# A change to a kernel

A Trainium2 kernel in Tile. Each change is traced through the code before it is run; then its result is given, and at the end why.

## The inputs

From the reference program:

~~~python
D_MODEL = 1024
BATCH = 1
SEQ = 256
DEPTH = 1
HEAD_DIM = 64
MEM_LEN = 256
NORM_EPS = 1e-6
NEG = -1e30
SCALE = HEAD_DIM ** -0.5
A_HEADS = 4
A_CONFIGS = ((128, 1), (512, 4), (2048, 16))
B_HEADS = 4
SB_BLOCK = 128
C_HEADS = 4
C_KV_HEADS = 2
C_WINDOW = 128
D_HEADS = 4
MOBA_BLOCK = 256
MOBA_TOPK = 3
MOBA_QCHUNK = 16
BAND_BLOCK = 128
REL_BUCKETS = 32
REL_MAX_DIST = 2048
A_BIAS_LO = 0
C_BIAS_LO = A_HEADS
D_BIAS_LO = A_HEADS + C_HEADS
REL_HEADS = A_HEADS + C_HEADS + D_HEADS
X_HEADS = 4
X_HEAD_DIM = 64
X_W = X_HEADS * X_HEAD_DIM
X_SCALE = X_HEAD_DIM ** -0.5
D_FF = 4 * D_MODEL
A_W = A_HEADS * HEAD_DIM
B_W = B_HEADS * HEAD_DIM
C_QW = C_HEADS * HEAD_DIM
C_KVW = C_KV_HEADS * HEAD_DIM
D_W = D_HEADS * HEAD_DIM
IN_WIDTH = 3 * A_W + 3 * B_W + C_QW + 2 * C_KVW + 3 * D_W
MIX_WIDTH = A_W + B_W + C_QW + D_W
kernel_name = "hybrid_dilated_stickbreak_swa_moba_block"
_drawn_inputs = setup_inputs
def setup_inputs(seed: int = 0) -> dict:
    key = jax.random.key(seed)
    ks = jax.random.split(key, 17)
    f32 = jnp.float32
    def nrm(k, shape, scale):
        return jax.random.normal(k, shape, f32) * scale
    def gain(k, shape):
        return 1.0 + 0.02 * jax.random.normal(k, shape, f32)
    return {
        "x": nrm(ks[0], (BATCH, SEQ, D_MODEL), 1.0),
        "mem": nrm(ks[1], (BATCH, MEM_LEN, D_MODEL), 1.0),
        "rel_table": nrm(ks[2], (REL_BUCKETS, REL_HEADS), 0.5),
        "g_mix": gain(ks[3], (DEPTH, D_MODEL)),
        "w_in": nrm(ks[4], (DEPTH, D_MODEL, IN_WIDTH), D_MODEL ** -0.5),
        "g_group": gain(ks[5], (DEPTH, MIX_WIDTH)),
        "sinks": nrm(ks[6], (DEPTH, C_HEADS), 0.5),
        "w_out": nrm(ks[7], (DEPTH, MIX_WIDTH, D_MODEL), MIX_WIDTH ** -0.5),
        "g_cross": gain(ks[8], (DEPTH, D_MODEL)),
        "g_mem": gain(ks[9], (DEPTH, D_MODEL)),
        "w_xq": nrm(ks[10], (DEPTH, D_MODEL, X_W), D_MODEL ** -0.5),
        "w_xkv": nrm(ks[11], (DEPTH, D_MODEL, 2 * X_W), D_MODEL ** -0.5),
        "w_xo": nrm(ks[12], (DEPTH, X_W, D_MODEL), X_W ** -0.5),
        "g_mlp": gain(ks[13], (DEPTH, D_MODEL)),
        "w_up": nrm(ks[14], (DEPTH, D_MODEL, D_FF), D_MODEL ** -0.5),
        "w_down": nrm(ks[15], (DEPTH, D_FF, D_MODEL), D_FF ** -0.5),
        "g_final": gain(ks[16], (D_MODEL,)),
    }
def setup_inputs(seed=0):
    import zlib
    import numpy as np
    out = dict(_drawn_inputs(seed))
    spreads = {}
    factors = {'g_group': 3.573,
     'sinks': 8.0,
     'g_cross': 8.0,
     'g_mem': 8.0,
     'g_mlp': 9.764,
     'g_final': 8.136}
    for name, (base, spread) in spreads.items():
        noise = np.random.default_rng([zlib.crc32(name.encode()), seed]).standard_normal(out[name].shape)
        drawn = base * np.exp(spread * noise) if base else spread * noise
        out[name] = __import__('jax').numpy.asarray(drawn.astype(out[name].dtype))
    for name, factor in factors.items():
        out[name] = (out[name] * factor).astype(out[name].dtype)
    return out
~~~

## The kernel

This version passes the check below.

~~~python
import math
from contextlib import ExitStack
import numpy as np
import concourse.bass as bass
import concourse.tile as tile
from concourse import mybir
from concourse.masks import make_identity
from concourse._compat import with_exitstack
F32 = mybir.dt.float32
F32R = mybir.dt.float32r
BF16 = mybir.dt.bfloat16
AF = mybir.ActivationFunctionType
ALU = mybir.AluOpType
PSUM = bass.MemoryType.PSUM
P = 128
S = 256
D = 1024
KB = D // P
FF = 4096
E = 64
EPS = 1e-6
RAW = 4
SPL = 15
MLP_RANK = 20.0
LEAD = 0.6
NPRE = 1
WARM = 30
FRONT = 20.0
EARLY = 1.0
NUDGE = 0.5
LAST = 2
SPLIT = 640
LASTC = 768
BIG = 1e30
KINDS = "FSSSMSSSSMSSSSFF"
STRIP = 384
NROW = 13
def _constants():
    d = np.arange(STRIP) - 127
    n = np.maximum(d, 0)
    nf = np.maximum(n, 1).astype(np.float32)
    large = 16 + (np.log(nf / np.float32(16)) / np.float32(math.log(2048 / 16)) * np.float32(16)).astype(np.int32)
    bucket = np.where(n < 16, n, np.minimum(large, 31))
    onehot = np.zeros((32, STRIP), np.float32)
    cols = np.arange(STRIP)[d >= 0]
    onehot[bucket[cols], cols] = -1.0
    cnt = ((d >= 0) & (d <= 128)).astype(np.int64) + ((d >= 0) & (d % 4 == 0)) + ((d >= 0) & (d % 16 == 0))
    mask = np.zeros((NROW, STRIP), np.float32)
    mask[0:4] = np.where(cnt > 0, -np.log(np.maximum(cnt, 1)), BIG)
    mask[4:8] = np.where((d >= 0) & (d < 128), 0.0, BIG)
    mask[8:12] = np.where(d >= 0, 0.0, BIG)
    mask[12] = np.where(d > 0, 0.0, BIG)
    return onehot, mask
class Buf:
    def __init__(self, plan, pool, shape, dtype, tag, bufs=1):
        self.pool, self.shape, self.dtype, self.tag, self.bufs = pool, list(shape), dtype, tag, bufs
        self.real = None
        self.parts = {}
        self.left = 0
        self.slot = None
        self.seq = plan.made.get(tag, 0)
        plan.made[tag] = self.seq + 1
        plan.slots.setdefault(tag, [0.0] * bufs)
    @property
    def t(self):
        if self.real is None:
            self.real = self.pool.tile(self.shape, self.dtype, tag=self.tag, name=f"{self.tag}_{self.seq}", bufs=self.bufs)
        return self.real
    def __getitem__(self, idx):
        return self.t[idx]
class Plan:
    CROSS = 0.2
    FIFO = ("raw", "w")
    DMA = 0.95
    FIRST = {"DMA": 1.7, "PE": 1.1, "ACT": 0.6, "DVE": 0.6, "POOL": 0.6}
    REFILL = 1.1
    SLACK = {"DVE": 0.3, "ACT": 0.4, "PE": 0.15}
    IDLE = 50.0
    def __init__(self):
        self.ops, self.made, self.slots = [], {}, {}
        self.fixed, self.boost, self.nudge = None, 0.0, 0.0
    def add(self, eng, cost, fn, r=(), w=(), alt=None):
        op = {"i": len(self.ops), "eng": eng, "cost": cost, "fn": fn, "pre": set(), "suc": [], "fixed": self.fixed, "boost": self.boost, "nudge": self.nudge, "alt": alt, "bufs": []}
        for keys, writes in ((r, False), (w, True)):
            for key in keys:
                buf, part = key if isinstance(key, tuple) else (key, None)
                if buf not in op["bufs"]:
                    op["bufs"].append(buf)
                for p, (last, readers) in buf.parts.items():
                    if part is None or p is None or p == part:
                        if last is not None:
                            op["pre"].add(last)
                        if writes:
                            op["pre"].update(readers)
        for keys, writes in ((r, False), (w, True)):
            for key in keys:
                buf, part = key if isinstance(key, tuple) else (key, None)
                if writes:
                    if part is None:
                        buf.parts.clear()
                    buf.parts[part] = (op["i"], [])
                else:
                    buf.parts.setdefault(part, (None, []))[1].append(op["i"])
        op["pre"].discard(op["i"])
        for buf in op["bufs"]:
            buf.left += 1
        for p in op["pre"]:
            self.ops[p]["suc"].append(op["i"])
        self.ops.append(op)
        return op
    def gap(self, a, eng):
        if a["eng"] == "DMA":
            return self.DMA
        return 0.0 if a["eng"] == eng else self.CROSS
    def arrange(self):
        ops = self.ops
        for op in reversed(ops):
            op["level"] = op["cost"] + op["boost"] + max((self.gap(op, ops[s]["eng"]) + ops[s]["level"] for s in op["suc"]), default=0)
        for op in ops:
            op["rank"] = 1e6 if op["eng"] == "DMA" else (op["level"] if op["fixed"] is None else op["fixed"]) + op["nudge"]
        free = dict(self.FIRST)
        able = {eng: [] for eng in free}
        wait = {op["i"]: len(op["pre"]) for op in ops}
        nexts = {tag: 0 for tag in self.made}
        order = []
        def enable(op):
            for eng in [op["eng"]] + ([op["alt"][0]] if op["alt"] else []):
                able[eng].append(op)
        def price(op, eng):
            return op["cost"] if eng == op["eng"] else op["alt"][1]
        def start(op, eng):
            at = free[eng]
            for p in op["pre"]:
                at = max(at, ops[p]["end"] + self.gap(ops[p], eng))
            taken = {}
            for buf in op["bufs"]:
                if buf.slot is None:
                    slots, n = sorted(self.slots[buf.tag]), taken.get(buf.tag, 0)
                    taken[buf.tag] = n + 1
                    if len(slots) <= n or buf.tag in self.FIFO and nexts[buf.tag] + n != buf.seq:
                        return None
                    at = max(at, slots[n] + (self.REFILL if eng == "DMA" and slots[n] else 0.0))
            return at
        for op in ops:
            if not op["pre"]:
                enable(op)
        while len(order) < len(ops):
            best = None
            for eng, cand in able.items():
                found = [(at, op) for op in cand for at in (start(op, eng),) if at is not None]
                if found:
                    t = min(at for at, _ in found)
                    slack = self.SLACK.get(eng, 1e-9)
                    at, op = max((x for x in found if x[0] <= t + slack),
                                 key=lambda x: (x[1]["rank"] - self.IDLE * (x[0] - t), -x[1]["i"]))
                    if best is None or (at, at + price(op, eng)) < best[:2]:
                        best = (at, at + price(op, eng), eng, op)
            assert best is not None, [o["eng"] for c in able.values() for o in c]
            at, end, eng, op = best
            for cand in able.values():
                if op in cand:
                    cand.remove(op)
            free[eng] = end
            op["at"], op["end"] = at, end
            if eng != op["eng"]:
                op["eng"], op["cost"], op["fn"] = op["alt"]
            order.append(op)
            for buf in op["bufs"]:
                if buf.slot is None:
                    buf.slot = True
                    self.slots[buf.tag].remove(min(self.slots[buf.tag]))
                    nexts[buf.tag] += 1
                buf.left -= 1
                if not buf.left:
                    self.slots[buf.tag].append(end + self.CROSS)
            for s in op["suc"]:
                wait[s] -= 1
                if not wait[s]:
                    enable(ops[s])
        return sorted(order, key=lambda op: op["at"])
    def issue(self):
        for op in self.arrange():
            if op["fn"] is not None:
                op["fn"]()
@with_exitstack
def trunk(ctx: ExitStack, tc: tile.TileContext, a: dict, out: bass.AP):
    nc = tc.nc
    ET = mybir.EngineType
    ctx.enter_context(tc.manual_schedule(engines={ET.PE, ET.Activation, ET.DVE, ET.Pool, ET.SP}))
    sb = ctx.enter_context(tc.tile_pool(name="sb", bufs=1))
    ps = ctx.enter_context(tc.tile_pool(name="ps", bufs=1, space=PSUM))
    dram = ctx.enter_context(tc.tile_pool(name="dram", bufs=1, space=bass.MemoryType.DRAM))
    plan = Plan()
    def buf(tag, shape, dtype=F32, bufs=1, pool=sb):
        return Buf(plan, pool, shape, dtype, tag, bufs)
    def pst(n=1):
        return buf("ps", [P, 512], F32, 4, ps)
    def acct():
        return buf("acc", [P, 512], F32, 4, ps)
    def act(n, fn, r, w, aps=0):
        plan.add("ACT", 0.02 + n * 0.00093 + 0.1 * aps, fn, r, w)
    def dve(n, fn, r, w, rate=1.05):
        plan.add("DVE", 0.065 + n * rate * 1e-3, fn, r, w)
    def copy(n, out_, in_, r, w):
        plan.add("DVE", 0.065 + n * 1.05e-3, lambda: nc.vector.tensor_copy(out_(), in_()), r, w,
                 ("ACT", 0.02 + n * 0.00093, lambda: nc.scalar.activation(out_(), in_(), AF.Copy)))
    def pool(cost, fn, r, w):
        plan.add("POOL", cost, fn, r, w)
    def pe(cost, fn, r, w):
        plan.add("PE", cost, fn, r, w)
    def dma(nbytes, fn, r, w):
        plan.add("DMA", max(0.06, nbytes / 360e3), fn, r, w)
    def dma_late(nbytes, fn, r, w):
        plan.add("POOL", 1.0, fn, r, w)
        plan.add("DMA", max(0.06, nbytes / 360e3), None, [], w)
    def row(ap, p=P):
        return bass.AP(tensor=ap.tensor, offset=ap.offset, ap=[[0, p], [1, ap.shape[-1]]])
    def tsl(t):
        return slice(t * P, (t + 1) * P)
    def nsl(n):
        return slice(n * 512, (n + 1) * 512)
    act(1300, lambda: nc.scalar.preload_act_table_set("natural_log_exp_and_others"), [], [])
    w_in, w_out = a["w_in"][0], a["w_out"][0]
    w_xq, w_xkv, w_xo = a["w_xq"][0], a["w_xkv"][0], a["w_xo"][0]
    w_up, w_down = a["w_up"][0], a["w_down"][0]
    def cols(w, c0, n=256):
        return w.rearrange("(kb p) c -> p kb c", p=P)[:, :, c0:c0 + n]
    def rows(w, r0, n=256):
        return w[r0:r0 + n, :].rearrange("(rb p) c -> p rb c", p=P)
    units = {}
    for i, n in enumerate(("aq", "ak", "av", "bq", "bk", "bv", "cq", "ckv", "dq", "dk", "dv")):
        units[n] = cols(w_in, 256 * i)
    for i in range(4):
        units["out", i] = rows(w_out, 256 * i)
    units["xk"], units["xv"], units["xq"], units["xo"] = cols(w_xkv, 0), cols(w_xkv, 256), cols(w_xq, 0), rows(w_xo, 0)
    for i in range(16):
        units["up", i], units["down", i] = cols(w_up, 256 * i), rows(w_down, 256 * i)
    parts = {}
    def load(u, *which):
        n, c = units[u].shape[1] // 2, units[u].shape[2]
        got = parts.setdefault(u, ([], n))[0]
        for part in which or range(2):
            raw = buf("raw", [P, n, c], F32, RAW)
            hi, lo = buf("w", [P, n, c], F32R, SPL), buf("w", [P, n, c], F32R, SPL)
            dma(n * c * 512, lambda raw=raw, part=part: nc.sync.dma_start(raw.t, units[u][:, part * n:(part + 1) * n]), [], [raw])
            if u == "cq":
                def view(z, r):
                    return z.t[:, :, tsl(r)].rearrange("p k (g e) -> p k g e", g=2)
                def src(z, r):
                    return z.t.rearrange("p k (g r e) -> p k r g e", g=2, r=2)[:, :, r]
                for r in range(2):
                    act(512, lambda raw=raw, hi=hi, r=r: nc.scalar.activation(view(hi, r), src(raw, r), AF.Copy),
                        [raw], [(hi, r)])
                    dve(512, lambda raw=raw, hi=hi, lo=lo, r=r: nc.vector.tensor_sub(
                        view(lo, r), src(raw, r), view(hi, r).bitcast(F32)), [raw, (hi, r)], [(lo, r)])
            else:
                act(1024, lambda raw=raw, hi=hi: nc.scalar.activation(hi.t, raw.t, AF.Copy), [raw], [hi])
                dve(1024, lambda raw=raw, hi=hi, lo=lo: nc.vector.tensor_sub(lo.t, raw.t, hi.t.bitcast(F32)), [raw, hi], [lo])
            got.append((hi, lo))
    def wt(u, k):
        got, n = parts[u]
        return got[k // n], k % n
    xt = []
    for t in range(2):
        xt.append(buf(f"x{t}", [P, D]))
    def load_x(t):
        dma(P * D * 4, lambda: nc.sync.dma_start(xt[t].t, a["x"][0, tsl(t), :]), [], [xt[t]])
    GN = ("g_mix", "g_cross", "g_mem", "g_mlp")
    grow = [buf("grow0", [KB, P]), buf("grow1", [3 * KB, P])]
    def load_gain(i, eng):
        j = max(i - 1, 0) * KB
        dma(4096, lambda: eng.dma_start(
            grow[i > 0].t[j:j + KB, :], a[GN[i]][0].rearrange("(k p) -> k p", p=P)), [], [(grow[i > 0], i)])
    load_x(0)
    load_gain(0, nc.scalar)
    load("av", 0)
    load_x(1)
    load("av", 1)
    ident, mhalf, warm = buf("ident", [P, P]), buf("mhalf", [P, 1]), buf("warm", [P, 512], BF16)
    pool(0.5, lambda: make_identity(nc, ident.t), [], [ident])
    pool(0.05, lambda: nc.gpsimd.memset(mhalf.t, -0.5), [], [mhalf])
    dve(512, lambda: nc.vector.memset(warm.t, 0.0), [], [warm])
    onehot, rel, smask = buf("q", [32, STRIP], F32, 2), buf("rel", [32, NROW]), buf("k", [NROW, STRIP], F32, 2)
    sink, nsink = buf("sink", [P, 4]), buf("nsink", [P, 4])
    pool(0.05, lambda: nc.gpsimd.memset(rel.t, 0.0), [], [rel])
    dma_late(40000, lambda: nc.gpsimd.dma_start(onehot.t, a["onehot"]), [], [onehot])
    dma_late(20000, lambda: nc.gpsimd.dma_start(rel[:, 0:12], a["rel_table"]), [], [rel])
    dma_late(20000, lambda: nc.gpsimd.dma_start(smask.t, a["smask"]), [], [smask])
    dma_late(20000, lambda: nc.gpsimd.dma_start(sink.t, row(a["sinks"])), [], [sink])
    load("aq")
    for i in range(1, 4):
        load_gain(i, nc.sync)
    vx = buf("vx", [P, 2, 4, E + 1])
    pool(0.1, lambda: nc.gpsimd.memset(vx[:, :, :, E:E + 1], 1.0), [], [(vx, 0), (vx, 1)])
    def warm_up(n):
        wps = acct()
        plan.fixed = -1.0
        for _ in range(n):
            pe(0.11, lambda: nc.tensor.matmul(wps[:, 0:P], warm[:, 0:P], warm[:, 0:P], start=True, stop=True), [warm], [wps])
        plan.fixed = None
    warm_up(WARM)
    gT = [buf("gT0", [P, 1, KB]), buf("gT1", [P, 3, KB])]
    def gains_T(i):
        n = grow[i].shape[0]
        gps = pst()
        pe(0.1, lambda: nc.tensor.transpose(gps[:, 0:n], grow[i].t, ident[0:n, 0:n]), [grow[i], ident], [gps])
        act(n, lambda: nc.scalar.activation(gT[i].t.rearrange("p g k -> p (g k)"), gps[:, 0:n], AF.Copy), [gps], [gT[i]])
    gains_T(0)
    def rstd_of(ssq, n):
        v, r = buf("var", [P, 1], F32, 4), buf("rstd", [P, 1], F32, 16)
        dve(1, lambda: nc.vector.tensor_scalar(v.t, ssq.t, 1.0 / n, EPS, op0=ALU.mult, op1=ALU.add), [ssq], [v])
        pool(0.5, lambda: nc.gpsimd.tensor_tensor(r.t, v.t, mhalf.t, op=ALU.pow), [v, mhalf], [r])
        return r
    def rstd_row(src, view, n):
        sq, ssq = buf("sq", [P, D], BF16, 1), buf("ssq", [P, 1], F32, 4)
        act(n, lambda: nc.scalar.activation(sq[:, 0:n], view(), AF.Square, accum_out=ssq.t), [src], [sq, ssq], 1)
        return rstd_of(ssq, n)
    def pair(tag, n, bufs):
        return tuple(buf(tag + x, [P, n, S], F32R, bufs) for x in ("hi", "lo"))
    def split_to(hl, key, sl, src, view, n):
        hi, lo = hl
        act(n, lambda: nc.scalar.activation(hi.t[sl], view(), AF.Copy), [src], [(hi, key)])
        dve(n, lambda: nc.vector.tensor_sub(lo.t[sl], view(), hi.t[sl].bitcast(F32)), [src, (hi, key)], [(lo, key)])
    def transpose(dst, src, view, n, keys):
        def go():
            for k in range(n):
                nc.tensor.transpose(dst[:, tsl(k)], view()[:, tsl(k)], ident.t)
        pe(0.109 * n, go, [ident] + keys, [dst])
    def gained_T(x, g, hl, t):
        tmp = buf("tmp", [P, KB, P], F32, 3)
        for n in range(2):
            ks = slice(4 * n, 4 * n + 4)
            pt = pst()
            transpose(pt, x, lambda n=n: x[:, nsl(n)], 4, [(x, n)])
            dve(512, lambda ks=ks, pt=pt: nc.vector.tensor_tensor(
                tmp[:, ks, :], pt.t.rearrange("p (k t) -> p k t", k=4), gT[g > 0][:, max(g - 1, 0), ks, None].to_broadcast([P, 4, P]),
                op=ALU.mult), [pt, gT[g > 0]], [(tmp, n)])
            split_to(hl, (t, n), (slice(None), ks, tsl(t)), (tmp, n), lambda ks=ks: tmp[:, ks, :], 512)
    def mm3(dst, l, r, start, stop):
        (lh, ll), (rh, rl) = l, r
        nc.tensor.matmul(dst, lh, rh, start=start, stop=False)
        nc.tensor.matmul(dst, lh, rl, start=False, stop=False)
        nc.tensor.matmul(dst, ll, rh, start=False, stop=stop)
    def both(hl, *idx):
        return tuple(z.t[idx] for z in hl)
    ALL = slice(None)
    def proj_T(dst, view, u, i, hT, price=0.327):
        for k in range(KB):
            w, j = wt(u, k)
            pe(price, lambda w=w, j=j, k=k: mm3(view(), both(w, ALL, j, tsl(i)), both(hT, ALL, k, ALL), k == 0, k == KB - 1),
               [*w] + [(z, (t, k // 4)) for z in hT for t in range(2)], [dst])
    def proj(dst, view, u, hT, t):
        for k in range(KB):
            w, j = wt(u, k)
            pe(0.327, lambda w=w, j=j, k=k: mm3(view(), both(hT, ALL, k, tsl(t)), both(w, ALL, j), k == 0, k == KB - 1),
               [*w] + [(z, (t, k // 4)) for z in hT], [dst])
    h1 = pair("hT", KB, 2)
    r1 = []
    for t in range(2):
        gained_T(xt[t], 0, h1, t)
        r1.append(rstd_row(xt[t], lambda t=t: xt[t].t, D))
    rq, rk = buf("rq", [P, S]), buf("rk", [P, S])
    pr = pst()
    def spread():
        for t in range(2):
            nc.tensor.transpose(pr[:, tsl(t)], r1[t].t.to_broadcast([P, P]), ident.t)
    pe(0.22, spread, [*r1, ident], [pr])
    act(256, lambda: nc.scalar.activation(rk.t, pr[:, 0:S], AF.Copy), [pr], [rk])
    act(256, lambda: nc.scalar.activation(rq.t, pr[:, 0:S], AF.Copy, scale=-0.125), [pr], [rq])
    bias = {gi: buf("w", [P, 4, S], F32, SPL) for gi in (0, 2, 3)}
    bias[1] = buf("past", [P, 1, S])
    dve(4, lambda: nc.vector.tensor_scalar(nsink.t, sink.t, -1.0, None, op0=ALU.mult), [sink], [nsink])
    pst0 = pst()
    dstrip = buf("dstrip", [NROW, STRIP], pool=dram)
    pe(0.65, lambda: nc.tensor.matmul(pst0[:NROW, :STRIP], rel.t, onehot.t, start=True, stop=True), [rel, onehot], [pst0])
    dve(STRIP, lambda: nc.vector.tensor_add(smask.t, pst0[:NROW, :STRIP], smask.t), [pst0, smask], [smask])
    dma_late(20000, lambda: nc.gpsimd.dma_start(dstrip.t, smask.t), [smask], [dstrip])
    def project(gi):
        n = "abcd"[gi]
        q, k = buf("q", [P, 2, S], F32, 2), buf("k", [P, 2, S], F32, 2)
        names = (n + "q", n + "k" if gi != 2 else "ckv")
        v = buf("v4", [P, 2, 4, E + 1], F32, 2) if gi != 2 else buf("v2", [P, 2, 2, E + 1])
        pool(0.1, lambda: nc.gpsimd.memset(v[:, :, :, E:E + 1], 1.0), [], [(v, 0), (v, 1)])
        def values():
            if gi:
                load(n + "v")
            for t in range(2):
                pv = acct()
                if gi:
                    proj(pv, lambda pv=pv: pv[:, 0:256], n + "v", h1, t)
                else:
                    for half in range(2):
                        for p in ((0, 0), (1, 0), (0, 1)):
                            for kk in range(4 * half, 4 * half + 4):
                                w, j = wt("av", kk)
                                pe(0.109, lambda p=p, kk=kk, w=w, j=j, t=t, pv=pv: nc.tensor.matmul(
                                    pv[:, 0:256], h1[p[0]][:, kk, tsl(t)], w[p[1]][:, j], start=kk == 0 and p == (0, 0),
                                    stop=kk == KB - 1 and p == (0, 1)), [w[p[1]], (h1[p[0]], (t, half))], [pv])
                act(256, lambda t=t, pv=pv: nc.scalar.activation(
                    v[:, t, :, 0:E], pv[:, 0:256].rearrange("p (h e) -> p h e", h=4), AF.Copy, scale=r1[t].t),
                    [pv, r1[t]], [(v, t)], 1)
        if gi == 0:
            values()
        for u, z, r in zip(names, (q, k), (rq, rk)):
            if u != "aq":
                load(u)
            acc = acct()
            for i in range(2):
                proj_T(acc, lambda acc=acc, i=i: acc[:, i * S:(i + 1) * S], u, i, h1)
            dve(512, lambda z=z, r=r, acc=acc: nc.vector.tensor_tensor(
                z.t, acc.t.rearrange("p (i t) -> p i t", i=2), r[:, None, :].to_broadcast([P, 2, S]), op=ALU.mult),
                [acc, r], [z])
        if gi == 2:
            pt = pst()
            transpose(pt, k, lambda: k[:, 1, :], 2, [k])
            for t in range(2):
                act(128, lambda t=t: nc.scalar.activation(
                    v[:, t, :, 0:E], pt[:, tsl(t)].rearrange("p (g e) -> p g e", g=2), AF.Copy), [pt], [(v, t)])
        elif gi:
            values()
        return q, k, v
    def own(h):
        return h // 2, h // 2, h % 2
    def grouped(h):
        return h % 2, 0, h // 2
    def transpose_probs(w, t):
        res = []
        for g in range(t + 1):
            pt, sT = pst(), buf("pT", [P, 4, P], F32, 3)
            heads = range(4) if t == 0 else (2 * g, 2 * g + 1)
            def go(pt=pt, heads=heads):
                for i, (h, j) in enumerate((h, j) for h in heads for j in range(t + 1)):
                    nc.tensor.transpose(pt[:, tsl(i)], w[:, h, tsl(j)], ident.t)
            pe(0.436, go, [ident] + [(w, h) for h in heads], [pt])
            copy(512, lambda sT=sT: sT.t, lambda pt=pt: pt.t.rearrange("p (i t) -> p i t", i=4), [pt], [sT])
            for i in range(len(heads)):
                res.append([(sT, i * (t + 1) + j) for j in range(t + 1)])
        return res
    def weigh(pT, v, kv, vkeys):
        py = pst()
        def view():
            return py[:, 0:4 * (E + 1)].rearrange("p (h e) -> p h e", h=4)
        for h in range(4):
            def go(h=h):
                for j, (z, i) in enumerate(pT[h]):
                    nc.tensor.matmul(view()[:, h, :], z[:, i, :], v[:, j, kv(h), :], start=j == 0, stop=j == len(pT[h]) - 1)
            pe(0.205 * len(pT[h]), go, [z for z, _ in pT[h]] + vkeys, [py])
        return py, view
    def divided(py, view, extra=None):
        y, rd = buf("y", [P, 4, E], F32, 2), buf("rd", [P, 4], F32, 4)
        if extra is None:
            dve(30, lambda: nc.vector.reciprocal(rd.t, view()[:, :, E]), [py], [rd])
        else:
            dve(4, lambda: nc.vector.tensor_add(extra.t, view()[:, :, E], extra.t), [py, extra], [extra])
            dve(30, lambda: nc.vector.reciprocal(rd.t, extra.t), [extra], [rd])
        dve(256, lambda: nc.vector.tensor_tensor(y.t, view()[:, :, 0:E], rd[:, :, None].to_broadcast([P, 4, E]), op=ALU.mult),
            [py, rd], [y])
        return y
    def flat(y):
        return y.t.rearrange("p h e -> p (h e)")
    def rows_of(half):
        return slice(half * E, half * E + E)
    def stack_k(k, view, n):
        ks = buf("ks", [P, 4, S], F32R, 1)
        for half in range(2):
            own, other, at = rows_of(half), rows_of(1 - half), slice(half, 2 * n, 2)
            act(n * S, lambda own=own, at=at: nc.scalar.activation(ks[own, at, :], view()[own, 0:n, :], AF.Copy), [k], [(ks, half)])
            dve(n * S, lambda own=own, other=other, at=at: nc.vector.tensor_sub(
                ks[other, at, :], view()[own, 0:n, :], ks[own, at, :].bitcast(F32)), [k, (ks, half)], [(ks, half)])
        return ks
    def stack_q(q, view):
        qs, ql = buf("qs", [P, 4, P], F32R, 1), lows[len(turns) % 2]
        turns.append(ql)
        for half in range(2):
            own, other, at = rows_of(half), rows_of(1 - half), slice(half, 4, 2)
            for r in (own, other):
                act(256, lambda r=r, own=own, at=at: nc.scalar.activation(qs[r, at, :], view()[own], AF.Copy), [q], [(qs, half)])
            dve(256, lambda own=own, at=at: nc.vector.tensor_sub(
                ql[own, at, :], view()[own], qs[own, at, :].bitcast(F32)), [q, (qs, half)], [(ql, half)])
        return qs, ql
    def stacked(dst, q, i, ks, j):
        qs, ql = q
        nc.tensor.matmul(dst, qs[:, i, :], ks[:, j, :], start=True, stop=False)
        nc.tensor.matmul(dst, ql[:, i, :], ks[:, j, :], start=False, stop=True)
    lows, turns = [buf(f"ql{i}", [P, 4, P], F32R) for i in range(2)], []
    for z in lows:
        pool(0.6, lambda z=z: nc.gpsimd.memset(z.t.bitcast(F32), 0.0), [], [z])
    g_group = buf("w", [P, D], F32, SPL)
    def attend(gi, t, q, k, v, yT):
        place = grouped if gi == 2 else own
        n = (t + 1) * P
        pz = [pst(), pst()]
        def zv(half, slot):
            return pz[half][:, slot * n:(slot + 1) * n]
        if t:
            ks, qs = stack_k(k, lambda: k.t, 1 if gi == 2 else 2), stack_q(q, lambda: q[:, :, tsl(1)])
            for half in range(2):
                def go(half=half):
                    for h in range(4):
                        qi, ki, hf = place(h)
                        if hf == half:
                            stacked(zv(half, qi), qs, 2 * qi + half, ks, 2 * ki + half)
                pe(0.436, go, [*qs, ks], [pz[half]])
        else:
            def go():
                for i in range(2):
                    for h in range(4):
                        qi, ki, half = place(h)
                        if qi == i:
                            hs = slice(half * E, half * E + E)
                            nc.tensor.matmul(zv(half, qi), q[hs, qi, tsl(t)], k[hs, ki, 0:n], start=True, stop=True)
            pe(0.872, go, [q, k], pz)
        w = buf("w4", [P, 4, n], F32, 2) if t else buf("w2", [P, 4, n], F32, 2)
        extra = None
        if gi == 1:
            c = buf("w4", [P, 4, n], F32, 2) if t else buf("w2", [P, 4, n], F32, 2)
            def mask():
                return bias[1][:, 0, 0:n][:, None, ::-1].to_broadcast([P, 2, n])
            for half in range(2):
                hk = [half, half + 2]
                wk, ck = [(w, h) for h in hk], [(c, h) for h in hk]
                def wh(half=half):
                    return w[:, half::2]
                def ch(half=half):
                    return c[:, half::2]
                dve(2 * n, lambda half=half, wh=wh: nc.vector.tensor_tensor(
                    wh(), pz[half][:, 0:2 * n].rearrange("p (i s) -> p i s", i=2), mask(), op=ALU.add), [pz[half], bias[gi]], wk)
                dve(2 * n, lambda wh=wh, ch=ch: nc.vector.tensor_scalar(ch(), wh(), -30.0, None, op0=ALU.max), wk, ck, 0.53)
                act(2 * n, lambda ch=ch: nc.scalar.activation(ch(), ch(), AF.Exp, scale=-1.0), ck, ck)
                act(2 * n, lambda ch=ch: nc.scalar.activation(ch(), ch(), AF.Ln, bias=1.0), ck, ck)
                dve(2 * n, lambda wh=wh, ch=ch: nc.vector.scalar_tensor_tensor(
                    ch(), wh(), -1.0, ch(), op0=ALU.mult, op1=ALU.max), wk + ck, ck)
                for h in hk:
                    dve(n, lambda h=h: nc.vector.tensor_tensor_scan(
                        c[:, h, ::-1], c[:, h, ::-1], c[:, h, ::-1], 0.0, op0=ALU.add, op1=ALU.bypass), [(c, h)], [(c, h)], 2.08)
                dve(2 * n, lambda wh=wh, ch=ch: nc.vector.tensor_tensor(ch(), wh(), ch(), op=ALU.add), wk + ck, ck)
                act(2 * n, lambda wh=wh, ch=ch: nc.scalar.activation(wh(), ch(), AF.Exp, scale=-1.0), ck, wk)
        else:
            nm = buf("nm", [P, 4], F32, 4)
            for h in range(4):
                qi, _, half = place(h)
                dve(n, lambda h=h, qi=qi, half=half: nc.vector.tensor_tensor_reduce(
                    out=w[:, h, :], in0=zv(half, qi), in1=bias[gi][:, h, 0:n][:, ::-1], op0=ALU.add, op1=ALU.min,
                    scale=1.0, scalar=nsink[:, h:h + 1] if gi == 2 else 3.0e38, accum_out=nm[:, h:h + 1]),
                    [pz[half], bias[gi]] + ([nsink] if gi == 2 else []), [(w, h), (nm, h)])
                act(n, lambda h=h: nc.scalar.activation(w[:, h, :], w[:, h, :], AF.Exp, bias=nm[:, h:h + 1], scale=-1.0),
                    [(w, h), (nm, h)], [(w, h)], 1)
            if gi == 2:
                extra = buf("extra", [P, 4], F32, 2)
                dve(4, lambda: nc.vector.tensor_add(extra.t, nm.t, sink.t), [nm, sink], [extra])
                act(4, lambda: nc.scalar.activation(extra.t, extra.t, AF.Exp), [extra], [extra])
        pT = transpose_probs(w, t)
        py, view = weigh(pT, v, (lambda h: h // 2) if gi == 2 else (lambda h: h), [(v, j) for j in range(t + 1)])
        if gi == 1:
            y = buf("y", [P, 4, E], F32, 2)
            copy(256, lambda: y.t, lambda: view()[:, :, 0:E], [py], [y])
        else:
            y = divided(py, view, extra)
        r = rstd_row(y, lambda: flat(y), 256)
        yn = buf("yn", [P, 256], F32, 2)
        dve(256, lambda: nc.vector.scalar_tensor_tensor(
            yn.t, flat(y), r.t, g_group[:, gi * 256:(gi + 1) * 256], op0=ALU.mult, op1=ALU.mult), [y, r, g_group], [yn])
        plan.boost = FRONT * (gi == 0) + EARLY * (1 - t)
        rows_T(yn, lambda: yn.t, yT, t)
        plan.boost = 0.0
    def rows_T(z, view, hl, t):
        pt = pst()
        transpose(pt, z, view, 2, [z])
        split_to(hl, t, (ALL, ALL, tsl(t)), pt, lambda: pt[:, 0:256].rearrange("p (k t) -> p k t", k=2), 256)
    def rows_mm(acc, hl, u, t, c0, c1, first, last):
        for j in range(2):
            w, k = wt(u, j)
            pe(0.65 * (c1 - c0) / 512, lambda w=w, k=k, j=j: mm3(
                acc[:, 0:c1 - c0], both(hl, ALL, j, tsl(t)), both(w, ALL, k, slice(c0, c1)), first and j == 0, last and j == 1),
               [*w] + [(z, t) for z in hl], [acc])
    yT = []
    qkv = project(0)
    gains_T(1)
    def toeplitz(gi, r0, n):
        def go():
            src = dstrip.t
            nc.gpsimd.dma_start(bias[gi].t, bass.AP(tensor=src.tensor, offset=src.offset + r0 * STRIP,
                                                    ap=[[1, P], [STRIP, n], [1, S]]))
        dma_late(n * P * S * 4, go, [dstrip], [bias[gi]])
    toeplitz(0, 0, 4)
    toeplitz(1, 12, 1)
    dma(P * D * 4, lambda: nc.sync.dma_start(g_group.t, row(a["g_group"])), [], [g_group])
    for gi in range(4):
        nxt = project(gi + 1) if gi < 3 else None
        if gi in (1, 2):
            toeplitz(gi + 1, 4 * gi, 4)
        if gi == 1:
            mem = [buf("tmp", [P, D], F32, 3) for _ in range(2)]
            for t in range(2):
                dma(P * D * 4, lambda t=t: nc.sync.dma_start(mem[t].t, a["mem"][0, tsl(t), :]), [], [mem[t]])
        yT.append(pair("yT", 2, 5))
        for t in range(2):
            attend(gi, t, *qkv, yT[gi])
        qkv = nxt
    mT = pair("hT", KB, 2)
    for t in range(2):
        r = rstd_row(mem[t], lambda t=t: mem[t].t, D)
        dve(1024, lambda t=t, r=r: nc.vector.tensor_scalar(mem[t].t, mem[t].t, r.t, None, op0=ALU.mult), [mem[t], r], [mem[t]], 0.53)
        gained_T(mem[t], 2, mT, t)
    pacc = [[acct() for n in range(2)] for t in range(2)]
    for gi in range(4):
        load(("out", gi))
    for u in ("xk", "xq", "xv", "xo"):
        load(u)
    for gi in range(4):
        for t in range(2):
            for n in range(2):
                rows_mm(pacc[t][n], yT[gi], ("out", gi), t, 512 * n, 512 * n + 512, gi == 0, gi == 3)
    pk = pst()
    for i in range(2):
        proj_T(pk, lambda i=i: pk[:, i * S:(i + 1) * S], "xk", i, mT)
    kx = stack_k(pk, lambda: pk.t.rearrange("p (i t) -> p i t", i=2), 2)
    for t in range(2):
        pv = pst()
        proj(pv, lambda pv=pv: pv[:, 0:256], "xv", mT, t)
        act(256, lambda t=t, pv=pv: nc.scalar.activation(
            vx[:, t, :, 0:E], pv[:, 0:256].rearrange("p (h e) -> p h e", h=4), AF.Copy), [pv], [(vx, t)])
    def residual(acc, t, r=None):
        for n in range(2):
            dve(512, lambda n=n: nc.vector.tensor_add(xt[t][:, nsl(n)], acc[n].t, xt[t][:, nsl(n)]), [acc[n], (xt[t], n)], [(xt[t], n)])
    h2, oT = pair("hT", KB, 2), pair("yT", 2, 5)
    h3 = pair("hT", KB, 2)
    r3 = []
    for t in range(2):
        plan.nudge = NUDGE * (1 - t)
        residual(pacc[t], t)
        gained_T(xt[t], 1, h2, t)
        r2, rs = rstd_row(xt[t], lambda t=t: xt[t].t, D), buf("rs", [P, 1], F32, 2)
        pool(0.1, lambda r2=r2, rs=rs: nc.gpsimd.tensor_scalar(rs.t, r2.t, -0.125, None, op0=ALU.mult), [r2], [rs])
        pq = pst()
        proj(pq, lambda pq=pq: pq[:, 0:256], "xq", h2, t)
        q2 = buf("yn", [P, 256], F32, 2)
        act(256, lambda q2=q2, pq=pq, rs=rs: nc.scalar.activation(q2.t, pq[:, 0:256], AF.Copy, scale=rs.t), [pq, rs], [q2], 1)
        pt = pst()
        transpose(pt, q2, lambda q2=q2: q2.t, 2, [q2])
        qs = stack_q(pt, lambda pt=pt: pt[:, 0:256].rearrange("p (i t) -> p i t", i=2))
        w, nm = buf("w4", [P, 4, S], F32, 2), buf("nm", [P, 4], F32, 4)
        pzs = [pst(), pst()]
        for half in range(2):
            def go(half=half, pzs=pzs, qs=qs):
                for g in range(2):
                    stacked(pzs[half][:, g * S:(g + 1) * S], qs, 2 * g + half, kx, 2 * g + half)
            pe(0.436, go, [*qs, kx], [pzs[half]])
        for half, pz in enumerate(pzs):
            dve(512, lambda half=half, pz=pz, nm=nm: nc.vector.tensor_reduce(
                nm[:, half::2], pz.t.rearrange("p (g s) -> p g s", g=2), axis=mybir.AxisListType.X, op=ALU.min),
                [pz], [(nm, half), (nm, half + 2)])
            for g in range(2):
                h = 2 * g + half
                act(256, lambda h=h, g=g, pz=pz, w=w, nm=nm: nc.scalar.activation(
                    w[:, h, :], pz[:, g * S:(g + 1) * S], AF.Exp, bias=nm[:, h:h + 1], scale=-1.0), [pz, (nm, h)], [(w, h)], 1)
        pT = transpose_probs(w, 1)
        py, view = weigh(pT, vx, lambda h: h, [(vx, 0), (vx, 1)])
        o = divided(py, view)
        rows_T(o, lambda o=o: flat(o), oT, t)
        acc = [acct(), acct()]
        for n in range(2):
            rows_mm(acc[n], oT, "xo", t, 512 * n, 512 * n + 512, True, True)
        residual(acc, t)
        plan.boost = LEAD * (1 - t)
        gained_T(xt[t], 3, h3, t)
        plan.boost = 0.0
        r = rstd_row(xt[t], lambda t=t: xt[t].t, D)
        plan.nudge = 0.0
        r3.append(buf("r3", [P, 1], F32, 2))
        pool(0.1, lambda t=t, r=r: nc.gpsimd.tensor_tensor(r3[t].t, r.t, r.t, op=ALU.mult), [r], [r3[t]])
    plan.fixed = MLP_RANK
    g_final = buf("w", [P, D], F32, SPL)
    dma(P * D * 4, lambda: nc.sync.dma_start(g_final.t, row(a["g_final"])), [], [g_final])
    def up_rows(i, hid, t):
        pu = pst()
        proj(pu, lambda: pu[:, 0:256], ("up", i), h3, t)
        r = buf("yn", [P, 256], F32, 2)
        act(256, lambda: nc.scalar.activation(r.t, pu[:, 0:256], AF.Relu), [pu], [r])
        dve(256, lambda: nc.vector.tensor_mul(r.t, r.t, r.t), [r], [r])
        rows_T(r, lambda: r.t, hid, t)
    def up(i, hid):
        pu, r = pst(), buf("q", [P, 2, S], F32, 2)
        for j in range(2):
            proj_T(pu, lambda j=j: pu[:, j * S:(j + 1) * S], ("up", i), j, h3, 0.355)
        act(512, lambda: nc.scalar.activation(r.t, pu.t.rearrange("p (i t) -> p i t", i=2), AF.Relu), [pu], [r])
        dve(512, lambda: nc.vector.tensor_mul(r.t, r.t, r.t), [r], [r])
        hi, lo = hid
        act(512, lambda: nc.scalar.activation(hi.t, r.t, AF.Copy), [r], [hi])
        dve(512, lambda: nc.vector.tensor_sub(lo.t, r.t, hi.t.bitcast(F32)), [r, hi], [lo])
    p = {}
    for n in (2, 3, 4, 5):
        p[n] = acct()
    for n in (1, 6, 7):
        p[n] = pst()
    mixed = [i for i in range(16) if KINDS[i] in "SM"]
    final = [i for i in range(16) if KINDS[i] == "F"]
    begun, left, right = set(), {}, {}
    over = {n: [i for i in mixed if KINDS[i] == "S" or n in (2, 3, 4, 5)][-1] if n in (1, 5, 6, 7) else -1 for n in p}
    def load_s(i):
        raw = buf(("hThi", "hTlo")[len(right) % 2], [P, 4, 512], F32, 2)
        u = units["down", i]
        for j in range(2):
            dma(P * D * 4, lambda j=j: nc.sync.dma_start(
                raw[:, 2 * j:2 * j + 2].rearrange("p n c -> p (n c)"), u[:, j]), [oT[1]], [(raw, j)])
        s, z = buf("tmp", [P, 2, 512], F32, 3), buf("tmp", [P, 2, 512], F32, 3)
        def split(n, tags, key, view):
            hi, lo = (buf(tag, [P, n, 512], F32R, bufs) for tag, bufs in tags)
            act(512 * n, lambda: nc.scalar.activation(hi.t, view(), AF.Copy), [key], [hi])
            dve(512 * n, lambda: nc.vector.tensor_sub(lo.t, view(), hi.t.bitcast(F32)), [key, hi], [lo])
            return hi, lo
        w2 = (("w", SPL), ("w", SPL))
        b00 = split(1, (("pT", 3), ("w2", 2)), (raw, 0), lambda: raw[:, 0:1])
        b1 = split(2, w2, (raw, 1), lambda: raw[:, 2:4])
        dve(1024, lambda: nc.vector.tensor_sub(s.t, raw[:, 1:2].to_broadcast([P, 2, 512]), raw[:, 0:4:3]), [raw], [s])
        t13 = split(2, w2, s, lambda: s.t)
        dve(512, lambda: nc.vector.tensor_sub(z[:, 0], raw[:, 3], s[:, 0]), [(raw, 1), s], [(z, 0)])
        dve(512, lambda: nc.vector.tensor_sub(z[:, 1], raw[:, 2], z[:, 0]), [(raw, 1), (z, 0)], [(z, 1)])
        t24 = split(2, w2, z, lambda: z.t)
        right[i] = {1: (b00, 0), 2: (b1, 0), 3: (b1, 1), 5: (t13, 0), 7: (t13, 1), 6: (t24, 0), 4: (t24, 1)}
    def up_s(i):
        pu, z = pst(), buf("w4", [P, 8, P], F32, 2)
        for j in range(2):
            proj_T(pu, lambda j=j: pu[:, j * S:(j + 1) * S], ("up", i), j, h3, 0.355)
        base = lambda: z[:, 0:4].rearrange("p i t -> p (i t)")
        act(512, lambda: nc.scalar.activation(base(), pu.t, AF.Relu), [pu], [(z, 0)])
        act(512, lambda: nc.scalar.activation(base(), base(), AF.Square), [(z, 0)], [(z, 0)])
        b = tuple(buf("yT" + x, [P, 4, P], F32R, 5) for x in ("hi", "lo"))
        act(512, lambda: nc.scalar.activation(b[0].t, z[:, 0:4], AF.Copy), [(z, 0)], [b[0]])
        dve(512, lambda: nc.vector.tensor_sub(b[1].t, z[:, 0:4], b[0].t.bitcast(F32)), [(z, 0), b[0]], [b[1]])
        if KINDS[i] == "S":
            m = 4
            dve(128, lambda: nc.vector.tensor_add(z[:, 4], z[:, 1], z[:, 3]), [(z, 0)], [(z, 1)])
            dve(256, lambda: nc.vector.tensor_sub(z[:, 5:7], z[:, 1:5:3], z[:, 0:1].to_broadcast([P, 2, P])), [(z, 0), (z, 1)], [(z, 2)])
            dve(128, lambda: nc.vector.tensor_sub(z[:, 7], z[:, 2], z[:, 6]), [(z, 0), (z, 2)], [(z, 3)])
        else:
            m = 2
            dve(256, lambda: nc.vector.tensor_sub(z[:, 4:6], z[:, 0:4:2], z[:, 1:4:2]), [(z, 0)], [(z, 1)])
        c = tuple(buf("yT" + x, [P, m, P], F32R, 5) for x in ("hi", "lo"))
        act(128 * m, lambda: nc.scalar.activation(c[0].t, z[:, 4:4 + m], AF.Copy), [(z, 1), (z, 2), (z, 3)][:m - 1], [c[0]])
        dve(128 * m, lambda: nc.vector.tensor_sub(c[1].t, z[:, 4:4 + m], c[0].t.bitcast(F32)),
            [(z, 1), (z, 2), (z, 3)][:m - 1] + [c[0]], [c[1]])
        left[i] = b, c
    def into(i, n, hl, at, wr, cs):
        first, last = n not in begun, over[n] == i
        begun.add(n)
        pe(0.70, lambda: mm3(p[n].t, both(hl, ALL, at), tuple(cs(x.t) for x in wr), first, last), [*hl, *wr], [p[n]])
    def down_s(i):
        b, c = left[i]
        for n, hl, at in ((1, b, 0), (2, b, 2), (3, c, 3), (5, c, 0), (7, c, 1), (6, c, 2), (4, b, 3)):
            wr, k = right[i][n]
            into(i, n, hl, at, wr, lambda x, k=k: x[:, k])
    def down_m(i):
        b, c = left[i]
        for j in range(2):
            w, k = wt(("down", i), j)
            for n, hl, at, half in ((2, b, 2 * j, 0), (4, b, 2 * j + 1, 0), (3, c, j, 1), (5, b, 2 * j + 1, 1)):
                into(i, n, hl, at, w, lambda x, k=k, half=half: x[:, k, nsl(half)])
    def gather():
        c1, u2, u3, u4, u5 = (buf(tag, [P, 512], F32, n) for tag, n in (("q", 2), ("k", 2), ("q", 2), ("k", 2), ("pT", 3)))
        act(512, lambda: nc.scalar.activation(c1.t, p[1].t, AF.Copy), [p[1]], [c1])
        for o, l, r in ((u2, p[6], c1), (u3, p[7], u2), (u4, p[5], u2), (u5, p[5], u3)):
            dve(512, lambda o=o, l=l, r=r: nc.vector.tensor_add(o.t, l.t, r.t), [l, r], [o])
        for t, n, u in ((0, 0, c1), (0, 1, u4), (1, 0, u3), (1, 1, u5)):
            dve(512, lambda t=t, n=n, u=u: nc.vector.scalar_tensor_tensor(
                xt[t][:, nsl(n)], u.t, r3[t].t, xt[t][:, nsl(n)], op0=ALU.mult, op1=ALU.add), [u, r3[t], (xt[t], n)], [(xt[t], n)])
    hid = {}
    for i in range(NPRE):
        load(("up", i))
        hid[i] = pair("yT", 2, 5)
    for t in range(2):
        for i in range(NPRE):
            up_rows(i, hid[i], t)
    for i in range(NPRE, 16):
        load(("up", i))
        if KINDS[i] == "F":
            hid[i] = pair("yT", 2, 5)
            up(i, hid[i])
        else:
            up_s(i)
        if i > NPRE:
            k = i - 1
            if KINDS[k] == "S":
                load_s(k)
                down_s(k)
            elif KINDS[k] == "M":
                load(("down", k))
                down_m(k)
            if k == mixed[-1]:
                gather()
                pieces = [[(p[2], 0, 512), (p[3], 512, D)], [(p[4], 0, 512), (acct(), 512, LASTC), (pst(), LASTC, D)]]
    for f, i in enumerate(final):
        load(("down", i))
        if f < len(final) - LAST:
            for t in range(2):
                for acc, c0, c1 in pieces[t]:
                    rows_mm(acc, hid[i], ("down", i), t, c0, c1, f == 0 and t == 1 and c0 > 0, False)
    for t in range(2):
        o, x = buf("tmp", [P, KB, P], F32, 3), xt[t]
        ssq, pre, var = buf("ssq3", [P, 4], F32, 2), buf("ssq", [P, 1], F32, 4), buf("var", [P, 1], F32, 4)
        sq, r = buf("sq", [P, D], BF16, 1), buf("rstd", [P, 1], F32, 16)
        for c, (acc, c0, c1) in enumerate(pieces[t]):
            cs, n = slice(c0, c1), c0 // 512
            for i in final[-LAST:]:
                rows_mm(acc, hid[i], ("down", i), t, c0, c1, False, i == final[-1])
            def ov(cs=cs, o=o):
                return o.t.rearrange("p k t -> p (k t)")[:, cs]
            dve(c1 - c0, lambda acc=acc, t=t, x=x, cs=cs, c0=c0, c1=c1: nc.vector.scalar_tensor_tensor(
                x[:, cs], acc[:, 0:c1 - c0], r3[t].t, x[:, cs], op0=ALU.mult, op1=ALU.add),
                [acc, r3[t], (x, n)], [(x, c0)])
            if c1 == D and t == 1:
                dve(c1 - c0, lambda x=x, cs=cs, c=c, sq=sq, ssq=ssq: nc.vector.tensor_tensor_reduce(
                    out=sq[:, cs], in0=x[:, cs], in1=x[:, cs], op0=ALU.mult, op1=ALU.add, scale=1.0, scalar=0.0,
                    accum_out=ssq[:, c:c + 1]), [(x, c0)], [sq, (ssq, c)])
            else:
                act(c1 - c0, lambda x=x, cs=cs, c=c, sq=sq, ssq=ssq: nc.scalar.activation(
                    sq[:, cs], x[:, cs], AF.Square, accum_out=ssq[:, c:c + 1]), [(x, c0)], [sq, (ssq, c)], 1)
            if c1 < D:
                if c == 0:
                    dve(1, lambda ssq=ssq, pre=pre: nc.vector.tensor_scalar(
                        pre.t, ssq[:, 0:1], 1.0 / D, EPS, op0=ALU.mult, op1=ALU.add), [(ssq, 0)], [pre])
                else:
                    dve(1, lambda ssq=ssq, pre=pre, c=c: nc.vector.scalar_tensor_tensor(
                        pre.t, ssq[:, c:c + 1], 1.0 / D, pre.t, op0=ALU.mult, op1=ALU.add), [(ssq, c), pre], [pre])
            else:
                dve(1, lambda ssq=ssq, pre=pre, c=c, var=var: nc.vector.scalar_tensor_tensor(
                    var.t, ssq[:, c:c + 1], 1.0 / D, pre.t, op0=ALU.mult, op1=ALU.add), [(ssq, c), pre], [var])
                pool(0.5, lambda var=var, r=r: nc.gpsimd.tensor_tensor(r.t, var.t, mhalf.t, op=ALU.pow), [var, mhalf], [r])
            plan.nudge = -1.0
            dve(c1 - c0, lambda cs=cs, x=x, ov=ov: nc.vector.tensor_mul(ov(), x[:, cs], g_final[:, cs]),
                [(x, c0), g_final], [(o, n)])
            plan.nudge = 0.0
        def ov(c0, c1, o=o):
            return o.t.rearrange("p k t -> p (k t)")[:, c0:c1]
        dve(SPLIT, lambda ov=ov, r=r: nc.vector.tensor_scalar(ov(0, SPLIT), ov(0, SPLIT), r.t, None, op0=ALU.mult),
            [(o, 0), (o, 1), r], [(o, 2)], 0.53)
        act(D - SPLIT, lambda ov=ov, r=r: nc.scalar.activation(ov(SPLIT, D), ov(SPLIT, D), AF.Copy, scale=r.t),
            [(o, 0), (o, 1), r], [(o, 3)], 1)
        for c, (c0, c1) in enumerate(((0, SPLIT), (SPLIT, D))):
            dma(P * 4 * (c1 - c0), lambda t=t, ov=ov, c0=c0, c1=c1: nc.sync.dma_start(out[0, tsl(t), c0:c1], ov(c0, c1)),
                [(o, 2 + c)], [])
    plan.issue()
_INS = ["x", "mem", "rel_table", "g_mix", "w_in", "g_group", "sinks", "w_out", "g_cross", "g_mem",
        "w_xq", "w_xkv", "w_xo", "g_mlp", "w_up", "w_down", "g_final"]
def kernel(**inputs):
    import concourse.bacc as _bacc
    from concourse.bass_utils import run_bass_kernel_spmd as _run
    nc = _bacc.Bacc("TRN2", target_bir_lowering=False, num_devices=1)
    host = {n: np.ascontiguousarray(np.asarray(inputs[n])) for n in _INS}
    host["onehot"], host["smask"] = _constants()
    arrays, args = {}, {}
    for n, v in host.items():
        arrays[f"in_{n}_dram"] = v
        args[n] = nc.dram_tensor(f"in_{n}_dram", v.shape, mybir.dt.from_np(v.dtype), kind="ExternalInput").ap()
    out = nc.dram_tensor("out_0_dram", (1, S, D), F32, kind="ExternalOutput").ap()
    with tile.TileContext(nc) as tc:
        trunk(tc, args, out)
    r = _run(nc, [arrays], core_ids=[0])
    return r.results[0]["out_0_dram"]
~~~

## The check

Each version is built for the chip and then run in the instruction-level simulator with its race detector on. The run must end, and the outputs must be finite and agree with the reference within bounds. A version can fail by a data race, a semaphore race, a deadlock, NaN or inf, wrong values, a read of memory that it has not written, or a refusal by the build. The simulator fills memory that was never written with NaN and refuses most reads of bytes that still belong to an earlier tile. Tile gives a tile its slot at its first write; tiles of one tag take their slots in the order in which the code first writes them, while other ready work may be reordered; a deadlock over slots is found when the kernel is built.

## Change 1, to the kernel above

~~~diff
--- before.py
+++ after.py
@@ -32,7 +32,7 @@
 SPLIT = 640
 LASTC = 768
 BIG = 1e30
-KINDS = "FSSSMSSSSMSSSSFF"
+KINDS = "FSSSSSSSSSSSSSSF"
 STRIP = 384
 NROW = 13
 def _constants():
@@ -306,10 +306,12 @@
         pe(0.1, lambda: nc.tensor.transpose(gps[:, 0:n], grow[i].t, ident[0:n, 0:n]), [grow[i], ident], [gps])
         act(n, lambda: nc.scalar.activation(gT[i].t.rearrange("p g k -> p (g k)"), gps[:, 0:n], AF.Copy), [gps], [gT[i]])
     gains_T(0)
+    last = []
     def rstd_of(ssq, n):
         v, r = buf("var", [P, 1], F32, 4), buf("rstd", [P, 1], F32, 16)
         dve(1, lambda: nc.vector.tensor_scalar(v.t, ssq.t, 1.0 / n, EPS, op0=ALU.mult, op1=ALU.add), [ssq], [v])
         pool(0.5, lambda: nc.gpsimd.tensor_tensor(r.t, v.t, mhalf.t, op=ALU.pow), [v, mhalf], [r])
+        last.append(v)
         return r
     def rstd_row(src, view, n):
         sq, ssq = buf("sq", [P, D], BF16, 1), buf("ssq", [P, 1], F32, 4)
@@ -373,7 +375,7 @@
     pst0 = pst()
     dstrip = buf("dstrip", [NROW, STRIP], pool=dram)
     pe(0.65, lambda: nc.tensor.matmul(pst0[:NROW, :STRIP], rel.t, onehot.t, start=True, stop=True), [rel, onehot], [pst0])
-    dve(STRIP, lambda: nc.vector.tensor_add(smask.t, pst0[:NROW, :STRIP], smask.t), [pst0, smask], [smask])
+    dve(STRIP, lambda: nc.vector.tensor_add(smask.t, pst0[:NROW, :STRIP], smask.t), [pst0, smask, last[-1]], [smask])
     dma_late(20000, lambda: nc.gpsimd.dma_start(dstrip.t, smask.t), [smask], [dstrip])
     def project(gi):
         n = "abcd"[gi]
~~~

### Trace

1. The diff, hunk by hunk.
 - `KINDS` becomes one F, fourteen S, one F. This reaches `mixed`, `final`, `over`, tags `w`, `raw`, `yT*`, `hT*`, `tmp`, and the tail's PSUM groups.
 - `last = []` and `last.append(v)` collect `var` Bufs.
 - The smask add lists `last[-1]` as a read, a planner key only.

2. `last[-1]`: is it defined? `rstd_row` runs twice in the `r1` loop before the smask line, so the list holds two Bufs and the entry is t=1's `v`. The dve op gains an edge from the op writing `v`, which depends on x1's square sum. Nothing in that chain reads `smask` or `dstrip`, so no cycle forms. `v` keeps its planner slot until this add; `var` has 4 and two are taken. The instruction operands stay the same. Other uses of the name `last` are locals or parameters of `into`, `rows_mm` and `Plan.add`. This closes.

3. The S run: do slots still suffice? First trip i=1: `up_s(1)` makes b and c, two `yThi` beside `hid[0]`. Trip i=2 adds two more, five in all, and then `down_s(1)` frees two. Middle trip i=8 has `hid[0]`, b7, c7, b8, c8: five. Last trip i=15: `hid[0]`, b14, c14, `hid[15]`: four. Tag `yThi` has 5.

4. `w`: an S block takes 4 tiles for up and 6 for b1, t13, t24. With `g_final` that is 11 of 15, released in the order of use. The former M positions took 4 for down instead of 6, so runs of S lengthen but no trip holds more than an earlier S trip did. `load_s` takes the one `hThi` or `hTlo` slot beside `h3`, alternating by `len(right)`. `s` and `z` take two of three `tmp`. No blocked cycle appears.

5. `over`: `mixed` is 1 to 14, so for n=1, 5, 6, 7 the result is 14. For 2, 3, 4 it is -1, leaving those groups open. At i=2, k=1, `begun` is empty and every p[n] gets `first` True once. At k=14 groups 1, 5, 6, 7 stop, and `gather()` reads them. These groups are sound.

6. The tail: `final = [0, 15]`, and `LAST = 2`. The condition `f < len(final) - LAST` is `f < 0`. For f=0 and f=1 it is false, so this call is never made: `rows_mm(acc, hid[i], ("down", i), t, c0, c1, f == 0 and t == 1 and c0 > 0, False)`. Before the diff `final` was [0, 14, 15], and f=0 ran it once.

7. Who else starts the tail's accumulators? `pieces[0]` is p[2] and p[3], `pieces[1]` begins with p[4]; `into` opened all three at k=1. But `(acct(), 512, LASTC)` and `(pst(), LASTC, D)` are new Bufs. Their only matmuls are now in the last loop: `rows_mm(acc, hid[i], ("down", i), t, c0, c1, False, i == final[-1])`. With first False, `mm3` issues start=False even for i=0, j=0. No memset or other write goes to either tile.

8. What do those banks hold? Tag `acc` has four banks, all held by p[2] to p[5]; the new `acct()` can only get p[5]'s bank after `gather`. The `ps` bank likewise comes from an earlier tile, since all four were used. By the Trainium skill's PSUM page, a matmul without `first_mm` adds where the bit is set, and bits stay set until another `first_mm` covers that region. p[5]'s matmuls wrote all 512 columns on 128 partitions, so columns 0:256 have their bits set. The first tail matmul therefore reads p[5]'s old sum as its addend, inside a new tile that has written nothing.

9. Is this schedule dependent? No: the missing start is in the flags, and p[5] is the only acc slot that can come free. If the access were let through, t=1's columns 512:1024 would carry foreign sums, large and finite.

10. Remaining places: `("down", 0)` and `("down", 15)` are loaded, 8 `w` tiles plus `g_final`, under 15. `hid[0]` lives to the end, and its products enter p[2], p[3], p[4] with start False correctly.

11. Ranking: the one fault is the two unopened accumulation groups, certain on every order. The accumulating matmul takes in bytes that still belong to an earlier tile, which the simulator should refuse before outputs are compared. If accumulation is not treated as such a read and no other check refuses it, the same fault would appear as wrong values. The forecast is a stale-tile read.

Verdict before the run: it reads memory that it has not written, or goes out of bounds (chance of passing: 3 in 100).

### Result

The version read memory that it had not written, or went out of bounds.

~~~text
RuntimeError: Attempt to read data for psum tensor acc_27_4038 (id: 134) accessed memory that's potentially conflicting with
  - acc_26_2402 (line 67, id: 117)
~~~

## Trying a fix

Step 7 found the fault. The reader `acc_27_4038` (id 134) is the `acct()` for columns 512 to `LASTC`; `acc_26_2402` (line 67, id 117) is `p[5]`. The tail loop must supply start=True at `final[0]` for both new t=1 pieces, `pst()` included, keeping all fourteen S blocks.

~~~diff
--- before.py
+++ after.py
@@ -805,5 +805,5 @@
             cs, n = slice(c0, c1), c0 // 512
             for i in final[-LAST:]:
-                rows_mm(acc, hid[i], ("down", i), t, c0, c1, False, i == final[-1])
+                rows_mm(acc, hid[i], ("down", i), t, c0, c1, i == final[0] and t == 1 and c0 > 0, i == final[-1])
             def ov(cs=cs, o=o):
                 return o.t.rearrange("p k t -> p (k t)")[:, cs]
~~~

At i=0 both new t=1 groups now open with start=True on their first matmul, while `p[2]`, `p[3]` and `p[4]`, opened by `into`, keep start=False. The operations, their costs and dependencies stay as built, so slots and order do not move. Each opened piece has its own bank, so its start clears no live group. The remaining risk is the accuracy of fourteen S blocks against the bounds, or a fault that the refused read hid. Chance of passing: 90 in 100.

The patched version passed the check.

The pass confirms that starting both new t=1 pieces at block 0 cures the refused read and that no second fault fails the check; the patched version was not run on a chip. The patch adds no ordering and gives up no part of the change. `i == final[0]` also holds when the middle loop runs, but there the tail never reaches that block, so no other place needs mending. No run tested the `pst()` piece alone.

## Why change 1 failed

The deciding rule is in the Trainium skill's PSUM page: without `first_mm`, a matmul adds where the bit is set. The earlier tile's matmuls set the bits of all its columns, so a chip would add that tile's old sums into columns 512:768 of t=1 and give wrong output (not run).

Before the change, `final` had three entries, so the middle loop ran once and its condition gave both new pieces their start. The tail's constant `False` was right only while that loop ran.

The trace in hindsight. The forecast was right. Steps 6 and 7 decided it.

Step 8's "can only get p[5]'s bank" and step 9's "p[5] is the only acc slot that can come free" are false. p[2] and p[3] are last used by t=0's tail updates, and p[4] by the first update of t=1's tail. None of these updates needs the new tile, so those banks too can come free before its first matmul. All four acc banks are candidates, and the message shows which was taken. The fault is the same in each.

Step 9 is also too sure of columns 768:1024. The `pst()` piece writes columns 0:256 of its bank. If that bank was last used by `pu` of `up(15)`, the start of the second `proj_T` cleared the bits of the whole bank and its matmuls set only those of columns 256:512. The piece's first matmul would then overwrite, and those sums would be right. In the bank of p[1], p[6] or p[7], with no later tile between, it would add old sums. So whether the missing start harms that piece depends on the bank it gets.

The result settles step 11's doubt: the simulator does treat the accumulating matmul as a read. The patched version's pass also supports the slot counts in steps 3 and 4.

To carry over. When a change alters how many blocks fall in a list whose head is handled by one loop and whose last `LAST` entries by another, recompute both trip counts and check that every newly allocated PSUM accumulator still gets start=True on its first matmul.
